# A change to a kernel

A Trainium2 kernel in raw Bass. Each change is traced through the code before it is run; then its result is given, and at the end why.

## The inputs

From the reference program:

~~~python
D_MODEL = 1024
BATCH = 1
SEQ = 256
DEPTH = 2
N_MIXERS = 4
HEAD_DIM = 64
N_HEADS = D_MODEL // HEAD_DIM
ROPE_THETA = 10000.0
RMS_EPS = 1e-6
NEG_INF = -1e30
ATTN_QBLOCK = 128
MOBA_BLOCK = 256
MOBA_TOPK = 3
MOBA_QCHUNK = 32
MLA_HEADS = N_HEADS
MLA_Q_LORA = 3 * D_MODEL // 8
MLA_KV_LORA = D_MODEL // 4
MLA_NOPE = HEAD_DIM
MLA_ROPE = HEAD_DIM // 2
MLA_V = HEAD_DIM
DIL_GROUPS = ((128, 1), (512, 4), (2048, 16))
DIL_HEADS = N_HEADS
DIL_BLOCK = 128
SB_HEADS = N_HEADS
SB_QBLOCK = 128
D_FF = ((8 * D_MODEL // 3 + 255) // 256) * 256
CONV_WIDTH = 3
CHUNK = 64
N_MIXERS_2 = 2
POOL_WINDOWS = (2, 4, 8, 16)
POOL_GROUPS = len(POOL_WINDOWS)
POOL_GW = D_MODEL // POOL_GROUPS
N_HEADS_2 = 16
HEAD_DIM_2 = D_MODEL // N_HEADS_2
LEFT_CHUNKS = 8
BAND_CHUNKS = LEFT_CHUNKS + 1
BAND = BAND_CHUNKS * CHUNK
REL_CLIP = 256
D_FF_2 = 2816
CONV_W = 3
N_A = (DEPTH + 1) // 2
N_B = DEPTH // 2
EPS = 1e-6
_drawn_inputs = setup_inputs
def setup_inputs(seed=0):
    out = dict(first_inputs(seed))
    for name, value in second_inputs(seed + 1).items():
        if name != "x":
            out[name + "_2"] = value
    return out
def setup_inputs(seed=0):
    import zlib
    import numpy as np
    out = dict(_drawn_inputs(seed))
    spreads = {}
    factors = {'norm_mix': 4.531,
     'b_q_norm': 8.0,
     'b_kv_norm': 8.0,
     'ffn_conv_b': 3.134,
     'mix_norm_2': 3.622,
     'ffn_norm_2': 3.356,
     'pool_b_2': 2.757,
     'attn_q_norm_2': 8.0,
     'attn_k_norm_2': 8.0,
     'attn_rel_bias_2': 5.712,
     'ffn_conv_b_2': 4.837}
    for name, (base, spread) in spreads.items():
        noise = np.random.default_rng([zlib.crc32(name.encode()), seed]).standard_normal(out[name].shape)
        drawn = base * np.exp(spread * noise) if base else spread * noise
        out[name] = jnp.asarray(drawn.astype(out[name].dtype))
    for name, factor in factors.items():
        out[name] = (out[name] * factor).astype(out[name].dtype)
    return out
~~~

## The kernel

This version passes the check below. Parts that the changes do not touch are left out, as marked.

~~~python
from contextlib import ExitStack
import numpy as np
import concourse.bass as bass
from concourse import mybir
F32 = mybir.dt.float32
F32R = mybir.dt.float32r
I32 = mybir.dt.int32
ALU = mybir.AluOpType
ACT = mybir.ActivationFunctionType
AX_X = mybir.AxisListType.X
S, D, KD = 256, 1024, 8
NF = 22
# ... lines 13 to 79 left out
def build(nc, dram, out):
    plan, first = unit_plan()
    N_UNITS = len(plan)
    with ExitStack() as ctx:
# ... lines 84 to 110 left out
        s_tp, s_pt, s_av, s_oh, s_ol = sem("s_tp"), sem("s_pt"), sem("s_av"), sem("s_oh"), sem("s_ol")
# ... lines 112 to 125 left out
        xx, xx_on = (x_mem[:, at:at + 2 * KD * S].rearrange("p (k w s) -> p k w s", k=KD, w=2) for at in (0, 56))
# ... lines 127 to 150 left out
        ox = sb("ox", [128, KD, 2, S], F32R, att_mem)
# ... lines 152 to 177 left out
        bank = [two_banks[i // 2][:, i % 2, :] for i in range(4)]
# ... lines 179 to 204 left out
        def unit(n):
            _, _, nk, w = plan[n]
            r = n % RING
            at = place(n)
            return (whi[r][:, at].rearrange("p (k n) -> p k n", k=nk),
                    wlo[r][:, at].rearrange("p (k n) -> p k n", k=nk))
        def place(n):
            _, _, nk, w = plan[n]
            on = 8 if first[DD] <= n < first[DD] + 12 else 0
            return slice(on, on + nk * w)
# ... lines 215 to 238 left out
        HALVES = ((0, slice(0, 128)), (1, slice(128, 384)))
# ... lines 240 to 252 left out
        def n_pair(s, j):
            return 8 * MIX[s] + j + 1
# ... lines 255 to 268 left out
        def av_bank(s, j):
            if s == B:
                return bk(s, 3)
            return bk(s, {A: (1, 3, 3, 2), DD: (3, 1, 3, 2)}[s][j // 2])
        def sync_program(e):
# ... lines 274 to 277 left out
            def load_bias(g):
# ... lines 279 to 281 left out
                elif g >= 2:
                    e.wait_ge(s_msk, n_pair(DD, 2 * (g - 2) + 1))
# ... lines 284 to 287 left out
            def load_quarter(n, q):
                at = slice(512 * q, 512 * q + 512)
                e.dma_start(raw[n][:, at], dram["a_first"][n, q]).then_inc(s_first[n][q], 16)
# ... lines 291 to 323 left out
        def tensor_program(e):
# ... lines 325 to 345 left out
            def across(n, b, k, a, kk, start, stop):
                wh, wl = unit(n)
                po = b[:, :].rearrange("p (m s) -> p m s", m=2)
                for m in range(2):
                    sl = slice(m * 128, (m + 1) * 128)
# ... lines 351 to 353 left out
            def block_wide(n, po, m, k, a, kk, start, stop):
                wh, wl = unit(n)
                sl = slice(m * 128, (m + 1) * 128)
# ... lines 357 to 461 left out
            def scores(s, j, heads):
                if j == 0:
                    e.wait_ge(s_rc, COL[s])
                elif j >= 2:
                    e.wait_ge(s_pt, n_pair(s, j - 2))
# ... lines 467 to 472 left out
            def transposes(s, j):
                e.wait_ge(s_nrm, n_pair(s, j))
                if s == B:
                    e.wait_ge(*((s_pt, n_pair(s, j - 1)) if j else (s_qre, 2)))
# ... lines 477 to 482 left out
            def values(s, j):
                b = av_bank(s, j)[:, 256 * (j % 2):256 * (j % 2) + 256]
                e.wait_ge(s_pt, n_pair(s, j))
                if s == B:
                    if j == 0:
                        e.wait_ge(s_ve, 4)
                    elif j % 2 == 0:
                        e.wait_ge(s_ol, n_pair(s, j - 1))
# ... lines 491 to 498 left out
                for h, q, c in ((0, 0, 0), (0, 1, 1), (1, 1, 2)):
                    for a in range(2):
                        o = slice(64 * a, 64 * a + 64)
                        col = slice((2 * j + a) * 64, (2 * j + a) * 64 + 64)
                        last = e.matmul(b[o, q * 128:(q + 1) * 128], vv[:, h, col], pt[:, a, c * 128:(c + 1) * 128],
                                        start=(h == 0), stop=(c != 1), skip_group_check=True)
                last.then_inc(s_av, 1)
            def project_01(s, u, ks):
                for k in ks:
# ... lines 508 to 510 left out
                    e.wait_ge(s_ol, n_pair(s, k))
                    for c in range(2):
                        last = across(u + c, bk(s, c), k, ox, k, k == 0, k == KD - 1)
                        if k == KD - 1:
                            last.then_inc(s_used, 1)
            def project(s, u, c, ks):
                if ks[0] == 0:
                    weights_here(u + c)
                    if s == B and c == 2:
                        e.wait_ge(s_msk, n_pair(s, 7))
                    else:
                        e.wait_ge(s_pt, n_pair(s, 4 + c))
                for k in ks:
                    last = across_wide(u + c, out_banks(c), k, ox, k, k == 0, k == KD - 1)
                if ks[-1] == KD - 1:
                    last.then_inc(s_used, 1)
            def heads_mixer(s):
# ... lines 528 to 536 left out
                def high(i, h, k):
# ... lines 538 to 546 left out
                    sl = slice(h * 128, (h + 1) * 128)
# ... lines 548 to 550 left out
                def low(i, h, k):
# ... lines 552 to 558 left out
                    sl = slice(h * 128, (h + 1) * 128)
                    return e.matmul(slot_bank(s, i, h)[:, :], x_of(s)[:, k, 0, sl], wl[:, k % 4, :], start=False,
                                    stop=k == KD - 1, skip_group_check=True)
                def high_high(i, h, k, at=slice(0, 512)):
                    wh, _ = unit(u + 2 * i + k // 4)
                    e.matmul(slot_bank(s, i, h)[:, at], x_of(s)[:, k, 0, h * 128:(h + 1) * 128], wh[:, k % 4, at],
                             start=k == 0, stop=False, skip_group_check=True)
                def low_high(i, h, k, at=slice(0, 512)):
                    wh, _ = unit(u + 2 * i + k // 4)
                    e.matmul(slot_bank(s, i, h)[:, at], x_of(s)[:, k, 1, h * 128:(h + 1) * 128], wh[:, k % 4, at],
                             start=False, stop=False, skip_group_check=True)
                def high_low(i, h, k, at=slice(0, 512)):
                    _, wl = unit(u + 2 * i + k // 4)
                    return e.matmul(slot_bank(s, i, h)[:, at], x_of(s)[:, k, 0, h * 128:(h + 1) * 128], wl[:, k % 4, at],
                                    start=False, stop=k == KD - 1, skip_group_check=True)
                LEFT, RIGHT = slice(0, 256), slice(256, 512)
# ... lines 575 to 656 left out
                def quarter(i, h, part):
# ... lines 658 to 660 left out
                    if part == 0:
# ... lines 662 to 667 left out
                        if s == A and i >= 4 and h == 1:
                            e.wait_ge(s_ol, n_pair(s, 2 * i - 7))
# ... lines 670 to 682 left out
                def turn_over(g):
                    e.wait_ge(s_ng, g + 1)
                    for q in range(2):
                        b = turn_bank(s, g, q)
                        if q == 1 and g >= 2:
                            e.wait_ge(s_ol, n_pair(s, 2 * g - 3))
                        for c in range(2):
                            at = q * 256 + c * 128
                            for h in range(2):
                                last = e.transpose(b[:, c * 256 + h * 128:c * 256 + (h + 1) * 128],
                                                   nkq[:, h, at:at + 128], ident)
# ... lines 694 to 700 left out
                def four_scores(g):
                    e.wait_ge(s_nat, n_kh(g, 1))
                    if g:
                        e.wait_ge(s_pt, n_pair(s, 2 * g - 1))
                    q, k = qT[g % 2], kT[g % 2]
                    for c in range(2):
                        for q0, k1 in ((0, 128), (128, 256)):
                            for t in range(4):
                                p = slice(32 * t, 32 * t + 32)
# ... lines 710 to 808 left out
            def latent_mixer():
                s = B
                u = first[B]
                def latent_half(i, h):
# ... lines 813 to 816 left out
                    sl = slice(h * 128, (h + 1) * 128)
# ... lines 818 to 848 left out
                def channels(n, b, col, nk, kk, at, parts=(0, 1)):
                    wh, wl = unit(n)
                    po = b[:, :].rearrange("p (m s) -> p m s", m=2)
                    for m in parts:
                        sl = slice(col + m * 128, col + (m + 1) * 128)
                        for k in range(nk):
                            last = three(po[:, m, :], wh[:, k, sl], wl[:, k, sl], ox[:, kk + k, 0, :],
                                         ox[:, kk + k, 1, :], m == 0 and k == 0, k == nk - 1)
# ... lines 857 to 866 left out
                def value_block(h, c):
                    n = u + 5 + 3 * c
                    wh, wl = unit(n)
                    sl = slice(h * 128, (h + 1) * 128)
# ... lines 871 to 876 left out
                    for k in range(2):
                        last = three(bk(s, 2 + h)[:, :], ox[:, 6 + k, 0, sl], ox[:, 6 + k, 1, sl], wh[:, k, :],
                                     wl[:, k, :], k == 0, k == 1)
                    last.then_inc(s_used if h == 1 else s_vp, 1)
                def query_rope(h):
                    n = u + 6
                    wh, wl = unit(n)
                    sl = slice(h * 128, (h + 1) * 128)
# ... lines 885 to 888 left out
                    for k in range(3):
                        last = three(bk(s, h)[:, :], ox[:, 3 + k, 0, sl], ox[:, 3 + k, 1, sl], wh[:, k, :], wl[:, k, :],
# ... lines 891 to 900 left out
                def turn_query_rope():
                    e.wait_ge(s_rope, 2)
                    for b in range(4):
                        for h in range(2):
                            at = (b % 2) * 256 + h * 128
                            last = e.transpose(TB[:, b // 2, at:at + 128], qrn[:, h, b * 128:(b + 1) * 128], ident)
                        if b % 2:
                            last.then_inc(s_qrt, 1)
                def group_scores(g):
# ... lines 910 to 915 left out
                    for j in (2 * g, 2 * g + 1):
                        if g:
                            e.wait_ge(s_msk, n_pair(s, j - 2))
                        for q0, q1, k1 in blocks:
                            for a in range(2):
                                p = slice(64 * a, 64 * a + 64)
                                e.matmul(score_banks(s, j)[:, a, q0:q0 + k1], qn[p, j, q0:q1], kn[p, j, 0:k1],
                                         start=(q0 == 0), stop=False, skip_group_check=True)
                    for q0, q1, k1 in blocks:
                        for t in range(4):
                            p = slice(32 * t, 32 * t + 32)
# ... lines 927 to 929 left out
                def rows(c, *ks):
                    for k in ks:
                        if k == 0:
                            weights_here(u + 10 + c)
                            e.wait_ge(*((s_qne, 4) if c == 0 else (s_msk, n_pair(s, 7))))
                        e.wait_ge(s_ol, n_pair(s, k))
                        last = across(u + 10 + c, out_bank(s, c), k, ox, k, k == 0, k == KD - 1)
# ... lines 937 to 999 left out
            def pool_mixer():
# ... lines 1001 to 1017 left out
                def linear(g):
# ... lines 1019 to 1021 left out
                    for k in (2 * g, 2 * g + 1):
                        x_here(s, k)
                        for h in range(2):
                            sl = slice(h * 128, (h + 1) * 128)
# ... lines 1026 to 1035 left out
                for g in range(NG):
                    b = bk(s, g)
                    e.wait_ge(s_zz, g + 1)
                    for m in range(2):
                        ch = slice(g * 256 + m * 128, g * 256 + (m + 1) * 128)
# ... lines 1041 to 1053 left out
        def scalar_program(e):
# ... lines 1055 to 1058 left out
            def hi(n):
# ... lines 1060 to 1065 left out
                e.activation(whi[n % RING][:, place(n)], raw[n % RAW][:, 0:nk * w], ACT.Copy).then_inc(s_hi, 1)
            def split_x(s, k):
                e.activation(x_of(s)[:, k, 0, :], xT[:, k, :], ACT.Copy, scale=gain_of(s, k)).then_inc(s_xh, 1)
# ... lines 1069 to 1118 left out
                        split_x(s, 6 + m)
            def high_sums(s):
                e.wait_ge(s_fs, LAYER[s] + 1)
                e.activation(sx[:, 0, :], ssum[:, 0, :], ACT.Copy).then_inc(s_sh, 1)
            def ffn(s, func):
                u = first[s]
                L = LAYER[s]
                cw = lambda tap, f: vcol("conv_w", (L * 3 + tap) * NF + f)
                cb = lambda f: vcol("conv_b", L * NF + f)
                def finish(i):
                    e.wait_ge(s_hb, n_ff(s, i))
                    e.activation(hx[:, 2 * i:2 * i + 2, 0, :], hb[:, :, :], ACT.Copy).then_inc(s_hh, 1)
                for i in range(11):
                    g, ct = gp[i % 2], cts[i % 2]
                    e.wait_ge(s_used, u + 2 * i + 1)
                    e.activation(g[:, :, 2:S + 2], ffn_banks(s, 2 * i)[:, :, 256:512], ACT.Copy).then_inc(s_gl, 1)
                    if i:
                        finish(i - 1)
                    e.wait_ge(s_gr, n_ff(s, i))
                    for m in range(2):
                        e.activation(ct[:, m, :], g[:, m, 0:S], ACT.Identity, scale=cw(0, 2 * i + m),
                                     bias=cb(2 * i + m)).then_inc(s_tap, 1)
                    hi(u + 2 * i + 5)
                    e.wait_ge(s_used, u + 2 * i + 2)
                    e.activation(ubs[i % 2][:, :, :], ffn_banks(s, 2 * i + 1)[:, :, 256:512], ACT.Copy).then_inc(s_ul, 1)
                    e.wait_ge(s_conv, n_ff(s, i))
                    e.activation(ct[:, :, :], ct[:, :, :], func).then_inc(s_act, 1)
                    hi(u + 2 * i + 6)
                finish(10)
                def halves(c):
                    m = 1 if c == 3 else 2
                    e.activation(rtmp[:, 0:m, :], ffn_banks(s, 2 + c)[:, 0:m, 256:512], ACT.Copy).then_inc(s_rl, 1)
                for q in range(9):
                    hi(u + 22 + q + 5)
                    if q % 3 == 2:
                        if s == F3 and q > 2:
                            e.wait_ge(s_res, n_res(s, q // 3 - 1))
                        e.wait_ge(s_used, u + 22 + q + 1)
                        halves(q // 3)
                        if s != F3:
                            next_input(s + 1, q // 3)
                if s == F3:
                    e.wait_ge(s_res, n_res(s, 2))
                e.wait_ge(s_half, L + 1)
                halves(3)
                if s != F3:
                    last_input(s + 1)
                    hi(u + 38)
            def exp_table():
                e.activation(small[:, 0, 8:9], ident[:, 0:1], ACT.Exp)
            def exponentials(s, j):
                sc, low, lsum = scs[j % 4], stat(1, j), stat(2, j)
                e.wait_ge(s_msk, n_pair(s, j))
                for a in range(2):
                    for h, sl in HALVES:
                        last = e.activation(sc[:, a, sl], sc[:, a, sl], ACT.Exp, scale=-1.0,
                                            bias=low[:, 2 * h + a:2 * h + a + 1],
                                            accum_out=lsum[:, 2 * h + a:2 * h + a + 1])
                last.then_inc(s_exp, 1)
            def weights_turned(s, j):
                e.wait_ge(s_tp, n_pair(s, j))
                if j >= 2:
                    e.wait_ge(s_av, n_pair(s, j - 2))
                e.activation(pts[j % 2][:, :, :], turned_banks(s, j)[:, :, 0:384],
                             ACT.Copy).then_inc(s_pt, 1)
            def outputs_hi(s, j):
                e.wait_ge(s_av, n_pair(s, j + 1))
                e.activation(ox[:, j:j + 2, 0, :], av_bank(s, j).rearrange("p (c s) -> p c s", c=2),
                             ACT.Copy).then_inc(s_oh, 2)
            def mixer_end(s, u):
                def split_pair(c):
                    e.wait_ge(s_res, n_res(s, c))
                    split_x(s + 1, 2 * c)
                    split_x(s + 1, 2 * c + 1)
                hi(u + 5)
                split_pair(0)
                split_pair(1)
                squares(s + 1, 0)
                squares(s + 1, 1)
                hi(u + 6)
                split_pair(2)
                squares(s + 1, 2)
                split_pair(3)
                squares(s + 1, 3)
                high_sums(s + 1)
                hi(u + 7)
                hi(u + 8)
            def heads_mixer(s):
                u = first[s]
                def half_here(i, h):
                    if h == 0:
                        e.wait_ge(s_h0, n_h0(s, i))
                    else:
                        e.wait_ge(s_used, u + 2 * i + 2)
                def natural(g, h):
                    half_here(KQ_SLOT[g], h)
                    e.wait_ge(s_rc, COL[s])
                    if g:
                        e.wait_ge(s_turn, n_turn(s, 2 * g - 1))
                    e.activation(nkq[:, h, :], slot_bank(s, KQ_SLOT[g], h)[:, :], ACT.Copy,
                                 scale=rcol[:, h:h + 1]).then_inc(s_cp, 1)
                    e.wait_ge(s_cp, n_kh(g, h))
                    if g:
                        e.wait_ge(s_hsq, g)
                    e.activation(hsq[:, h, :], nkq[:, h, :], ACT.Square).then_inc(s_ac, 1)
                def value(p, h):
                    half_here(V_SLOT[p], h)
                    e.wait_ge(s_rc, COL[s])
                    e.activation(vv[:, h, p * 512:(p + 1) * 512], slot_bank(s, V_SLOT[p], h)[:, :], ACT.Copy,
                                 scale=rcol[:, h:h + 1]).then_inc(s_vv, 1)
                def turned_over(g):
                    for part, t in ((1, kT), (0, qT)):
                        dst = t[g % 2]
                        e.wait_ge(s_turn, n_turn(s, 2 * g + 1 - part))
                        if g >= 2:
                            e.wait_ge(s_sc, n_pair(s, 2 * (g - 2) + 1))
                        kw = {"scale": (small[:, 10, 0:1] if part == 0 else vcol("k_norm", 0))}
                        e.activation(dst[:, :, :].rearrange("p c s -> p (c s)"),
                                     turn_bank(s, g, 1 - part)[:, :], ACT.Copy, **kw).then_inc(s_te, 1)
                if s == A:
                    hi(u + 5)
                    value(0, 0)
                    value(0, 1)
                    hi(u + 6)
                    hi(u + 7)
                    hi(u + 8)
                    exponentials(s, 0)
                    exponentials(s, 1)
                    hi(u + 9)
                    weights_turned(s, 0)
                    weights_turned(s, 1)
                    hi(u + 10)
                    outputs_hi(s, 0)
                    hi(u + 11)
                    exponentials(s, 2)
                    exponentials(s, 3)
                    hi(u + 12)
                    weights_turned(s, 2)
                    weights_turned(s, 3)
                    outputs_hi(s, 2)
# ... lines 1259 to 1267 left out
                    outputs_hi(s, 4)
# ... lines 1269 to 1273 left out
                    outputs_hi(s, 6)
                    e.wait_ge(s_vec, 16)
                else:
                    e.activation(small[:, 10, 0:1], vcol("q_norm", 0), ACT.Copy, scale=0.125)
# ... lines 1278 to 1298 left out
                    outputs_hi(s, 0)
# ... lines 1300 to 1309 left out
                    outputs_hi(s, 2)
# ... lines 1311 to 1318 left out
                    outputs_hi(s, 4)
# ... lines 1320 to 1324 left out
                    outputs_hi(s, 6)
                mixer_end(s, u + 12)
            def latent_mixer():
# ... lines 1328 to 1345 left out
                def latents_kv():
                    for h in range(2):
                        e.activation(krn[:, h, :], bk(s, h)[:, 256:288], ACT.Copy,
                                     scale=rcol[:, h:h + 1]).then_inc(s_kr, 1)
                    e.wait_ge(s_ly, 1)
                    for h in range(2):
                        e.activation(cc[:, h, 384:640], bk(s, h)[:, 0:256], ACT.Copy,
                                     scale=ly[:, 2 + h:3 + h]).then_inc(s_cc, 1)
                def latents_q():
                    e.wait_ge(s_ly, 2)
                    for h in range(2):
                        e.activation(cc[:, h, 0:384], bk(s, 2 + h)[:, 0:384], ACT.Copy,
                                     scale=ly[:, h:h + 1]).then_inc(s_cc, 1)
                LT = [TB[:, 0, 0:256], TB[:, 1, 0:256], SB[:, 1, 0:256]]
                def latent_hi(t, c):
                    gain = vcol("b_q_norm", c) if c < 3 else vcol("b_kv_norm", c - 3)
                    e.wait_ge(s_lt, t + 1)
                    e.activation(ox[:, 3 + c, 0, :], LT[t % 3], ACT.Copy, scale=gain).then_inc(s_ch, 1)
                def key_rope():
                    e.wait_ge(s_lt, 3)
                    e.activation(krt[:, :], LT[2], ACT.Copy).then_inc(s_krt, 1)
                def keys(b):
                    if b < 3:
                        e.wait_ge(s_kn, b + 1)
                    else:
                        e.wait_ge(s_used, u + 5)
                    e.activation(kn[:, 2 * b:2 * b + 2, :].rearrange("p c s -> p (c s)"), bk(s, b % 2)[:, :],
                                 ACT.Copy).then_inc(s_kne, 1)
                def value_block(h, c):
                    if h == 1:
                        e.wait_ge(s_used, u + 6 + 3 * c)
                    else:
                        e.wait_ge(s_vp, c + 1)
                    e.activation(vv[:, h, c * 512:(c + 1) * 512], bk(s, 2 + h)[:, :],
                                 ACT.Copy).then_inc(s_ve, 1)
                def queries(b):
                    if b % 2:
                        e.wait_ge(s_used, u + 8 + 2 * (b // 2))
                    else:
                        e.wait_ge(s_qn, b // 2 + 1)
                    e.activation(qn[:, 2 * b:2 * b + 2, :].rearrange("p c s -> p (c s)"),
                                 bk(s, (2, 3, 2, 2)[b])[:, :], ACT.Copy).then_inc(s_qne, 1)
                def query_rope(q):
                    e.wait_ge(s_qrt, q + 1)
                    e.activation(qr[:, 2 * q:2 * q + 2, :].rearrange("p c s -> p (c s)"), TB[:, q, :],
                                 ACT.Copy).then_inc(s_qre, 1)
                hi(u + 5)
                exp_table()
                squares_kv(0)
                squares_kv(1)
                hi(u + 6)
                latents_kv()
                latent_hi(0, 3)
                latent_hi(1, 4)
                squares_q(0)
                key_rope()
                squares_q(1)
                keys(0)
                keys(1)
                latents_q()
                keys(2)
                latent_hi(3, 0)
                latent_hi(4, 1)
                latent_hi(5, 2)
                keys(3)
                hi(u + 7)
                hi(u + 8)
                value_block(0, 0)
                value_block(1, 0)
                hi(u + 9)
                queries(0)
                hi(u + 10)
                queries(1)
                query_rope(0)
                query_rope(1)
                hi(u + 11)
                value_block(0, 1)
                exponentials(s, 0)
                queries(2)
                exponentials(s, 1)
                weights_turned(s, 0)
                exponentials(s, 2)
                value_block(1, 1)
                weights_turned(s, 1)
                exponentials(s, 3)
                outputs_hi(s, 0)
                queries(3)
                weights_turned(s, 2)
                exponentials(s, 4)
                weights_turned(s, 3)
                exponentials(s, 5)
                outputs_hi(s, 2)
                weights_turned(s, 4)
                exponentials(s, 6)
                weights_turned(s, 5)
                exponentials(s, 7)
                outputs_hi(s, 4)
                weights_turned(s, 6)
                hi(u + 12)
                weights_turned(s, 7)
                hi(u + 13)
                outputs_hi(s, 6)
                hi(u + 14)
                mixer_end(s, u + 10)
            def pool_mixer():
                s = POOL
                u = first[s]
                e.wait_ge(s_rc, COL[s])
                for g in range(NG):
                    b = bk(s, g)
                    if g < 3:
                        e.wait_ge(s_pp, g + 1)
                    else:
                        e.wait_ge(s_used, u + 1)
                    for h in range(2):
                        last = e.activation(zz[:, h, g * 256:(g + 1) * 256], b[:, h * 256:(h + 1) * 256], ACT.Copy,
                                            scale=ra[:, 2 + h:3 + h])
                    last.then_inc(s_zz, 1)
                def average(k):
                    g, m = k // 2, k % 2
                    e.wait_ge(s_zw, g + 1)
                    done = e.activation(pu[:, k, :], bk(s, g)[:, m * 256:(m + 1) * 256], ACT.Identity,
                                        scale=vcol("pool_scale", k), bias=bs[:, k:k + 1])
                    if m == 1:
                        done.then_inc(s_uu, 1)
                def averages(g):
                    average(2 * g)
                    average(2 * g + 1)
                def split_pair(g):
                    e.wait_ge(s_res, n_res(s, g))
                    split_x(F2, 2 * g)
                    split_x(F2, 2 * g + 1)
                averages(0)
                average(2)
                split_pair(0)
                average(3)
                squares(F2, 0)
                split_pair(1)
                averages(2)
                squares(F2, 1)
                split_pair(2)
                averages(3)
                squares(F2, 2)
                split_pair(3)
                squares(F2, 3)
                high_sums(F2)
                hi(u + 5)
            def hi_quarter(n, q):
                at = slice(512 * q, 512 * q + 512)
                e.wait_ge(s_first[n][q], 16)
                last = e.activation(whi[n][:, at], raw[n][:, at], ACT.Copy)
                last.then_inc(s_hi if q == 3 else s_hq, 1)
            e.dma_start(raw[0][:, 0:512], dram["a_first"][0, 0]).then_inc(s_first[0][0], 16)
            e.wait_ge(s_ones, 1)
            e.activation(small[:, 0, 8:9], ones[:, 0:1], ACT.Exp)
            for k in range(KD):
                e.wait_ge(s_x[k if k < 2 else k // 2 + 1], 16)
                split_x(A, k)
                hi_quarter(k // 4, k % 4)
                if k == 1:
                    squares(A, 0)
# ... lines 1507 to 1513 left out
            for part in range(2):
                for h in range(2):
                    last = e.activation(sx[:, part, h * 128:(h + 1) * 128], ident, ACT.Copy,
# ... lines 1517 to 1528 left out
        def vector_program(e):
# ... lines 1530 to 1535 left out
            def lo(n):
# ... lines 1537 to 1540 left out
                e.tensor_tensor(wlo[n % RING][:, place(n)], raw[n % RAW][:, 0:nk * w],
                                whi[n % RING][:, place(n)].bitcast(F32), ALU.subtract).then_inc(s_lo, 1)
            def split_x(s, k):
                e.wait_ge(s_xh, n_x(s, k))
                e.scalar_tensor_tensor(out=x_of(s)[:, k, 1, :], in0=xT[:, k, :], scalar=gain_of(s, k),
                                       in1=x_of(s)[:, k, 0, :].bitcast(F32), op0=ALU.mult,
                                       op1=ALU.subtract).then_inc(s_xl, 1)
# ... lines 1548 to 1587 left out
            def low_sums(s):
                e.wait_ge(s_sh, LAYER[s] + 1)
                e.tensor_tensor(sx[:, 1, :], ssum[:, 0, :], sx[:, 0, :].bitcast(F32), ALU.subtract).then_inc(s_hs, 1)
# ... lines 1591 to 1596 left out
            def norm_parts(s, col):
# ... lines 1598 to 1600 left out
                e.tensor_tensor(rr[:, 1, 0:2], col, rr[:, 0, 0:2].bitcast(F32), ALU.subtract).then_inc(s_rr, 1)
# ... lines 1602 to 1663 left out
            def ffn(s):
# ... lines 1665 to 1679 left out
                def low(i):
                    e.wait_ge(s_hh, n_ff(s, i))
                    e.tensor_tensor(hx[:, 2 * i:2 * i + 2, 1, :], hb[:, :, :],
                                    hx[:, 2 * i:2 * i + 2, 0, :].bitcast(F32), ALU.subtract).then_inc(s_hl, 1)
# ... lines 1684 to 1704 left out
                        kept(e.scalar_tensor_tensor(out=ct[:, m, :], in0=g[:, m, 1:S + 1], scalar=cw(1, 2 * i + m),
                                                    in1=ct[:, m, :], op0=ALU.mult, op1=ALU.add))
                    for m in range(2):
                        e.wait_ge(s_dv, own["n"] - 1 + m)
                        last = e.scalar_tensor_tensor(out=ct[:, m, :], in0=g[:, m, 2:S + 2], scalar=cw(2, 2 * i + m),
                                                      in1=ct[:, m, :], op0=ALU.mult, op1=ALU.add)
                    last.then_inc(s_conv, 1)
                    e.wait_ge(s_ul, n_ff(s, i))
                    summed = e.tensor_tensor(ub[:, :, :], ffn_banks(s, 2 * i + 1)[:, :, 0:256], ub[:, :, :], ALU.add)
                    if s == F3:
                        kept(summed)
                        after_own()
                        summed = e.tensor_tensor(ub[:, :, :], ub[:, :, :], rbb, ALU.mult)
                    summed.then_inc(s_ub, 1)
                    lo(n + 5)
                product(10)
                lo(u + 26)
                low(10)
                for q in range(9):
                    lo(u + 22 + q + 5)
                    if q % 3 == 2:
                        residual(s, q // 3, u + 22 + q)
                        if s != F3:
                            next_input(s + 1, q // 3)
                residual_6(s)
                if s != F3:
                    split_x(s + 1, 6)
                    if s + 1 == POOL:
                        fold(ssum, s_add, n_add(POOL, 2))
                        e.wait_ge(s_sq6, 1)
                        e.tensor_tensor(ssum[:, 0, :], ssum[:, 0, :], sq[:, 0, :], ALU.add).then_inc(s_fold, 1)
                        fold(ssum2, s_add2, 2)
                        e.wait_ge(s_sq6, 2)
                        e.tensor_tensor(ssum2[:, 0, :], ssum2[:, 0, :], sq2[:, 0, :], ALU.add).then_inc(s_fold, 1)
                    lo(u + 36)
                residual_7(s)
                if s != F3:
                    split_x(s + 1, 7)
                    if s + 1 != POOL:
                        add_squares(s + 1, 3)
                    if s + 1 in FOLD:
                        e.wait_ge(s_add, n_add(s + 1, 3))
                        e.tensor_tensor(ssum[:, 0, :], ssum[:, 0, :], ssum[:, 1, :], ALU.add).then_inc(s_fold, 1)
                    if s + 1 != POOL:
                        lo(u + 37)
            def shifted(s, j, scale, mask):
                sc, low = scs[j % 4], stat(1, j)
                e.wait_ge(s_sc, n_pair(s, j))
                if j >= 4:
                    e.wait_ge(s_tp, n_pair(s, j - 4))
                for a in range(2):
                    for h, sl in HALVES:
                        last = e.tensor_tensor_reduce(sc[:, a, sl], score_banks(s, j)[:, a, sl], mask[:, a, sl], -scale, 3e38, ALU.add,
                                                      ALU.min, low[:, 2 * h + a:2 * h + a + 1])
                last.then_inc(s_msk, 1)
            def normalize(s, j):
                sc, lsum, linv = scs[j % 4], stat(2, j), stat(3, j)
                e.wait_ge(s_exp, n_pair(s, j))
                kept(e.reciprocal(linv, lsum))
                after_own()
                for a in range(2):
                    for h, sl in HALVES:
                        last = e.tensor_scalar(sc[:, a, sl], sc[:, a, sl], linv[:, 2 * h + a:2 * h + a + 1], None,
                                               ALU.mult)
                last.then_inc(s_nrm, 1)
            def outputs_lo(s, j):
# ... lines 1771 to 1776 stand in the diff
                lo(u + 5)
                split_x(s + 1, 0)
                split_x(s + 1, 1)
                residual(s, 2, u + 2)
                split_x(s + 1, 2)
                split_x(s + 1, 3)
                add_squares(s + 1, 1)
                lo(u + 6)
                split_x(s + 1, 4)
                split_x(s + 1, 5)
                add_squares(s + 1, 2)
                residual(s, 3, u + 3)
                split_x(s + 1, 6)
                split_x(s + 1, 7)
                add_squares(s + 1, 3)
                fold_sums(s + 1)
                low_sums(s + 1)
                lo(u + 7)
            def heads_mixer(s):
                u = first[s]
                def begin():
                    norm_col(s)
                    if s == A:
                        norm_parts(s, rcol)
                        lo(u + 3)
                def row_tables():
                    e.wait_ge(s_row, 1)
                    e.wait_ge(s_sin, 16)
                    by = TB[:, 0, 0:S]
                    e.tensor_tensor(cosr, cst("cos0"), by, ALU.mult)
                    e.tensor_tensor(sinr, sin0[:, :], by, ALU.mult)
                    kept(e.scalar_tensor_tensor(out=minus, in0=sin0[:, :], scalar=-1.0, in1=by, op0=ALU.mult,
                                                op1=ALU.mult))
                    after_own()
                def rotated(g, h):
                    i = KQ_SLOT[g]
                    ps = slot_bank(s, i, h)[:, :].rearrange("p (c s) -> p c s", c=2)
                    dst = (kT, qT)[h][g % 2]
                    if h == 0:
                        e.wait_ge(s_h0, n_h0(s, i))
                    else:
                        e.wait_ge(s_used, u + 2 * i + 2)
                    if g >= 2:
                        e.wait_ge(s_sc, n_pair(s, 2 * (g - 2) + 1))
                    if g or h:
                        e.wait_ge(s_nat, n_kh(g, h) - 1)
                    e.tensor_tensor(rtmp[:, 0, :], ps[:, 1, :], minus, ALU.mult)
                    e.tensor_tensor(rtmp[:, 1, :], ps[:, 0, :], sinr, ALU.mult)
                    e.tensor_tensor(dst[:, :, :], ps, cosrr, ALU.mult).then_inc(s_ev, 1)
                    e.wait_ge(s_ev, n_kh(g, h))
                    e.tensor_tensor(dst[:, :, :], dst[:, :, :], rtmp[:, :, :], ALU.add).then_inc(s_nat, 1)
                def head_scales(g):
                    ss, vs, ys, tt = (small[:, q, :] for q in (7, 8, 9, 11))
                    e.wait_ge(s_ac, 2 * g + 2)
                    e.tensor_reduce(ss, hsq[:, :, :].rearrange("p t (h d) -> p (t h) d", d=64), AX_X,
                                    ALU.add).then_inc(s_hsq, 1)
                    e.wait_ge(s_hsq, g + 1)
                    kept(e.tensor_scalar(vs, ss, 1.0 / 64, EPS, ALU.mult, ALU.add))
                    kept(rsqrt(vs, ys, tt))
                def scaled(g):
                    after_own()
                    ys = small[:, 9, :]
                    n16 = nkq[:, :, :].rearrange("p t (h d) -> p (t h) d", d=64)
                    e.tensor_tensor(n16, n16, ys.unsqueeze(2).to_broadcast([128, 16, 64]), ALU.mult).then_inc(s_ng, 1)
                def normed(g):
# ... lines 1842 to 1853 left out
                if s == A:
# ... lines 1855 to 1870 left out
                    outputs_lo(s, 0)
# ... lines 1872 to 1880 left out
                    outputs_lo(s, 2)
# ... lines 1882 to 1889 left out
                    outputs_lo(s, 4)
# ... lines 1891 to 1895 left out
                    outputs_lo(s, 6)
                    e.wait_ge(s_vec, 16)
                else:
# ... lines 1899 to 1912 left out
                    outputs_lo(s, 0)
# ... lines 1914 to 1921 left out
                    outputs_lo(s, 2)
# ... lines 1923 to 1928 left out
                    outputs_lo(s, 4)
# ... lines 1930 to 1935 left out
                    outputs_lo(s, 6)
                mixer_end(s, u + 12)
            def latent_mixer():
                s = B
                u = first[B]
                def latent_norm(part):
                    at = slice(2 * part, 2 * part + 2)
                    e.wait_ge(s_lsq, 4 - 2 * part)
                    kept(e.tensor_scalar(lv[:, at], tcol[:, at], 1.0 / (256 if part else 384), EPS, ALU.mult, ALU.add))
                    kept(rsqrt(lv[:, at], lt[:, at], rt))
                    after_own()
                    e.tensor_tensor(ly[:, at], lt[:, at], rcol, ALU.mult).then_inc(s_ly, 1)
                LT = [TB[:, 0, 0:256], TB[:, 1, 0:256], SB[:, 1, 0:256]]
                def latent_lo(t, c):
                    gain = vcol("b_q_norm", c) if c < 3 else vcol("b_kv_norm", c - 3)
                    e.wait_ge(s_ch, t + 1 if t < 2 else t)
                    e.scalar_tensor_tensor(out=ox[:, 3 + c, 1, :], in0=LT[t % 3], scalar=gain,
                                           in1=ox[:, 3 + c, 0, :].bitcast(F32), op0=ALU.mult,
                                           op1=ALU.subtract).then_inc(s_cl, 1)
                def key_rope():
                    tmp = rtmp[:, :, 0:32]
                    e.wait_ge(s_kr, 2)
                    e.tensor_tensor(tmp[:, :, 0:16], krn[:, :, 16:32], sin1[:, :, 0:16], ALU.mult)
                    kept(e.tensor_tensor(tmp[:, :, 16:32], krn[:, :, 0:16], sin1[:, :, 16:32], ALU.mult))
                    after_own()
                    kept(e.tensor_tensor(krn[:, :, :], krn[:, :, :], cos1, ALU.mult))
                    after_own()
                    for h in range(2):
                        last = e.tensor_tensor(kr4[:, h, :, :], krn[:, h, :].unsqueeze(1).to_broadcast([128, 4, 32]),
                                               tmp[:, h, :].unsqueeze(1).to_broadcast([128, 4, 32]), ALU.add)
                    last.then_inc(s_krr, 1)
                def query_rope(h):
                    ps = bk(s, h)[:, :].rearrange("p (h d) -> p h d", d=32)
                    tm = scs[h][:, :, :].rearrange("p a k -> p (a k)")[:, 0:512]
                    tm3 = tm.rearrange("p (h d) -> p h d", d=32)
                    q3 = qrn[:, h, :].rearrange("p (h d) -> p h d", d=32)
                    wide = lambda x, at, n: x[:, h, at:at + n].unsqueeze(1).to_broadcast([128, 16, n])
                    if h == 0:
                        e.wait_ge(s_qr, 1)
                    else:
                        e.wait_ge(s_used, u + 7)
                    e.tensor_tensor(tm3[:, :, 0:16], ps[:, :, 16:32], wide(sin1, 0, 16), ALU.mult)
                    e.tensor_tensor(tm3[:, :, 16:32], ps[:, :, 0:16], wide(sin1, 16, 16), ALU.mult)
                    kept(e.tensor_tensor(q3, ps, wide(cos1, 0, 32), ALU.mult))
                    after_own()
                    e.tensor_tensor(qrn[:, h, :], qrn[:, h, :], tm, ALU.add).then_inc(s_rope, 1)
                def pair(j):
                    shifted(s, j, 96 ** -0.5, mask0)
                norm_col(s)
                lo(u + 4)
                latent_norm(1)
                key_rope()
                latent_lo(0, 3)
                latent_lo(1, 4)
                lo(u + 5)
                latent_norm(0)
                lo(u + 6)
                latent_lo(3, 0)
                latent_lo(4, 1)
                latent_lo(5, 2)
                lo(u + 7)
                lo(u + 8)
                query_rope(0)
                query_rope(1)
                lo(u + 9)
                lo(u + 10)
                pair(0)
                pair(1)
                normalize(s, 0)
                pair(2)
                normalize(s, 1)
                pair(3)
                normalize(s, 2)
                lo(u + 11)
                normalize(s, 3)
                outputs_lo(s, 0)
                pair(4)
                pair(5)
# ... lines 2014 to 2020 stand in the diff
                outputs_lo(s, 4)
                lo(u + 12)
                lo(u + 13)
                outputs_lo(s, 6)
                lo(u + 14)
                mixer_end(s, u + 10)
            def pool_gains():
                v = lambda name: vec[:, VEC_AT[name]:VEC_AT[name] + 8]
                e.tensor_tensor(gg, v("norm_final"), v("mix_norm_2"), ALU.mult)
                e.tensor_tensor(bs, v("pool_b"), v("pool_scale"), ALU.mult)
                e.memset(gain2[:, :, 0:1], 1.0)
                last2 = vec[:, VEC_AT["norm_final"] + 6:VEC_AT["norm_final"] + 8].unsqueeze(2)
                e.tensor_tensor(gain2[:, :, 1:2], last2, last2, ALU.mult).then_inc(s_gg, 1)
                e.wait_ge(s_gg, 1)
            def pool_mixer():
                s = POOL
                u = first[s]
                e.wait_ge(s_sum, s + 1)
                sums = SB[:, 0, 0:4].rearrange("p (h w) -> p h w", h=2)
                e.tensor_scalar(va[:, 0:2], sums[:, :, 0], 1.0 / D, EPS, ALU.mult, ALU.add)
                kept(e.tensor_scalar(va[:, 2:4], sums[:, :, 1], 1.0 / D, None, ALU.mult))
                after_own()
                kept(e.scalar_tensor_tensor(out=va[:, 2:4], in0=va[:, 0:2], scalar=EPS, in1=va[:, 2:4], op0=ALU.mult,
                                            op1=ALU.add))
                rsqrt(va, ra, ta).then_inc(s_rc, 1)
                norm_parts(s, ra[:, 0:2])
                norm_diag(s)
                norm_row(s, 0)
                e.wait_ge(s_rb, ROW[s])
                e.wait_ge(s_xh, n_x(s, KD - 1))
                def normed(*chunks):
                    for k in chunks:
                        kept(e.scalar_tensor_tensor(out=xT[:, k, :], in0=xT[:, k, :], scalar=vcol("norm_final", k),
                                                    in1=rb[:, :], op0=ALU.mult, op1=ALU.mult))
                def averages(g):
                    xp = xT[:, 2 * g:2 * g + 2, :]
                    e.wait_ge(s_uu, g + 1)
                    after_own()
                    e.tensor_tensor(xp, xp, pu[:, 2 * g:2 * g + 2, :], ALU.add).then_inc(s_res, 1)
                normed(0, 1, 2)
                averages(0)
                normed(3)
                split_x(F2, 0)
                split_x(F2, 1)
                averages(1)
                normed(4, 5)
                split_x(F2, 2)
                split_x(F2, 3)
                normed(6, 7)
                averages(2)
                add_squares(F2, 1)
                split_x(F2, 4)
                split_x(F2, 5)
                averages(3)
                add_squares(F2, 2)
                split_x(F2, 6)
                split_x(F2, 7)
                lo(u + 3)
                add_squares(F2, 3)
                fold_sums(F2)
                low_sums(F2)
                lo(u + 4)
            e.memset(ones[:, :], 1.0).then_inc(s_ones, 1)
            e.memset(ones_r[:, :].bitcast(F32), 1.0).then_inc(s_ones_r, 1)
            def lo_quarter(n, q):
                at = slice(512 * q, 512 * q + 512)
# ... lines 2087 to 2090 left out
                e.tensor_tensor(wlo[n][:, at], raw[n][:, at], whi[n][:, at].bitcast(F32),
                                ALU.subtract).then_inc(s_lo if q == 3 else s_lq, 1)
# ... lines 2093 to 2155 left out
    return tuple(np.tile(f(ang).astype(np.float32), (4, 1)) for f in (np.cos, np.sin))
# ... lines 2157 to 2173 left out
    both = []
# ... lines 2175 to 2177 left out
    return np.ascontiguousarray(np.stack(both, 1), dtype=np.float32)
# ... lines 2179 to 2233 left out
~~~

## The check

Each version is built for the chip and then run in the instruction-level simulator with its race detector on. The run must end, and the outputs must be finite and agree with the reference within bounds. A version can fail by a data race, a semaphore race, a deadlock, NaN or inf, wrong values, a read of memory that it has not written, or a refusal by the build. The simulator fills memory that was never written with NaN and refuses most reads of bytes that still belong to an earlier tile. The race detector takes semaphore waits and drains, with what follows from them, as order. Queue order serves between TensorE's matmuls and transposes, except in the row-tile case below; on another engine it does not order a compute instruction's write after an earlier compute instruction's read, whatever the distance. It also counts as data races, when nothing orders them, two engines on one PSUM bank and 32-partition quadrant, reads included; two matmuls from different row tiles of one tiling mode into one bank and quadrant; and two Pool instructions in which different Q7 cores both read or both write the same 16 partitions, the cores being counted from each operand's start partition. A wait on an engine's compute instruction covers its earlier compute instructions. Most reads of SBUF or PSUM bytes last written under another tensor's name are refused, padding included.

## Change 1, to the kernel above

~~~diff
--- before.py
+++ after.py
@@ -1771,6 +1771,11 @@
                 e.wait_ge(s_oh, n_pair(s, j + 1))
                 e.tensor_tensor(ox[:, j:j + 2, 1, :], av_bank(s, j).rearrange("p (c s) -> p c s", c=2),
                                 ox[:, j:j + 2, 0, :].bitcast(F32), ALU.subtract).then_inc(s_ol, 2)
+            def output_lo(s, j):
+                at = slice(256 * (j % 2), 256 * (j % 2) + 256)
+                e.wait_ge(s_oh, n_pair(s, j - j % 2 + 1))
+                e.tensor_tensor(ox[:, j, 1, :], av_bank(s, j)[:, at], ox[:, j, 0, :].bitcast(F32),
+                                ALU.subtract).then_inc(s_ol, 1)
             def mixer_end(s, u):
                 residual(s, 0, u)
                 residual(s, 1, u + 1)
@@ -2014,7 +2019,8 @@
                 normalize(s, 4)
                 pair(6)
                 normalize(s, 5)
-                outputs_lo(s, 2)
+                output_lo(s, 2)
+                output_lo(s, 3)
                 pair(7)
                 normalize(s, 6)
                 normalize(s, 7)
~~~

### Trace

1. Hunk one adds `output_lo(s, j)`: it waits `s_oh >= n_pair(s, j - j % 2 + 1)`, reads half a PSUM bank `av_bank(s, j)[:, at]` and `ox[:, j, 0, :]`, writes `ox[:, j, 1, :]`, and increments `s_ol` by 1. Hunk two, in the latent mixer (s = B), replaces `outputs_lo(s, 2)` by `output_lo(s, 2)` and `output_lo(s, 3)`, between `normalize(s, 5)` and `pair(7)`.

2. Shapes. `av_bank(B, j)` is `bk(s, 3)`, 512 fp32 columns. For j=2, `at` = 0:256; for j=3, `at` = 256:512. `values` writes pair j into `[256 * (j % 2) : +256]`, the same halves. `ox` is [128, 8, 2, 256], so `ox[:, 2, 1, :]` is [128, 256], matching. The old form viewed the bank as "p (c s)" with c = j, j+1: the same mapping. Values are the same.

3. Operand legality. in0 is PSUM, in1 is SBUF bitcast to F32, and the output is F32R in SBUF. One PSUM tensor input is within the Trainium skill's limit for VectorE. The dtypes are those of the removed call. `ox[:, j, 0, :].bitcast(F32)` has the form used in `latent_lo`, `ox[:, 3 + c, 0, :].bitcast(F32)`. Legal.

4. Wait value. n_pair(s, j) = 8*MIX[s] + j + 1. For j=2: 2 - 0 + 1 = 3, giving base+4. For j=3: 3 - 1 + 1 = 3, giving base+4. `outputs_hi(s, 2)` increments `s_oh` by 2, from base+2 to base+4. Both calls therefore follow the ScalarE copy that wrote `ox[:, 2:4, 0, :]`, which itself waited `s_av >= n_pair(s, 3)`, so both pairs' matmuls had finished.

5. Semaphore count. Previously `s_ol` rose from base+2 to base+4 in one step; now it goes base+3, then base+4. Total per mixer stays 8. Both increments come from compute instructions of VectorE, whose queue the skill gives as strict FIFO, so they arrive in order and no other increment can satisfy base+3.

6. Who waits on `s_ol`? `values(B, j)` for j even and nonzero: `s_ol >= n_pair(s, j - 1)`. For j=4 that is n_pair(3) = base+4, which needs both halves. So the matmul for pair 4, rewriting bank 3, starts after both reads. Closed by `e.wait_ge(s_ol, n_pair(s, j - 1))`.

7. Does anything get released early at base+3? `rows(c, k)` waits `s_ol >= n_pair(s, k)`: for k=2, base+3; for k=3, base+4. Previously k=2 passed only at base+4. Now `across` with k=2 reads `ox[:, 2, 0, :]` and `ox[:, 2, 1, :]`, both complete at base+3: the low half by `output_lo(2)`, the high half by `s_oh`, which VectorE had awaited. Data is sound.

8. Can the early release create a bank conflict? `rows` writes `out_bank(s, c)`, while `output_lo(s, 3)` still reads bank `bk(s, 3)`. If out_bank were that bank, a conflict would arise, but pair 4's values would also corrupt it during accumulation over k = 0..7; the accumulator must outlive later `values` writes to bk(s, 3). The row c=0 starts after `(s_qne, 4)`, the final `queries(3)` evacuation, and c=1 after `s_msk` of pair 7; the `out_bank` definition is left out, yet this accumulator cannot share bk(s, 3) with values j=4..7 if the passing result is right.

9. Another early release: could the matmul with k=2 overwrite something whose old reader was ordered only by base+4? `across` writes only `out_bank`, already written at k=0 and k=1. The first-use waits stand at k == 0, so the k=2 wait carries no bank guard. The weights wait also stands at k == 0.

10. Does any ox overlay matter? `ox[:, 3..7]` in B holds latents earlier: `ox[:, 3 + c, ...]` for c up to 4, read by `channels`, `value_block` and `query_rope`. `output_lo(s, 3)` writes `ox[:, 3, 1, :]`, last read by the query units. Is that order kept? It follows s_oh of `outputs_hi(s, 2)`, after `s_av` of pair 3, on TensorE after those reads; `queries(3)` also precedes it on ScalarE. The removed write to the same bytes stood at the same position.

11. VectorE neighbours: two instructions touch disjoint ox slices, both read bank 3. `pair(7)` waits its own semaphore, s_sc, and writes `scs[3]`; no new dependency. Deadlock: `output_lo(3)` needs nothing beyond `output_lo(2)`, so no cycle.

12. Later users see base+4 unchanged: `outputs_lo(s, 4)` then gives base+6. Riskiest access is the `output_lo(s, 3)` PSUM read against TensorE's next writes to bank 3; `e.wait_ge(s_ol, n_pair(s, j - 1))` at base+4 closes it. The forecast is a pass.

Verdict before the run: it passes the check (chance of passing: 93 in 100).

### Result

The version passed the check. It also gave the right result on a Trainium2 chip.

## Why change 1 passed

A near version failed with a data race:

~~~text
PsumBankConflict: PSUM bank conflict (core 0): Activation READ(banks1) and the earlier PE WRITE(banks1) both use PSUM bank 3, partitions 0-31, and nothing orders them: the earlier instruction is PE instruction #2290 and engine Activation is only synchronized with PE instructions through #2285.
Prior Instruction I-7251 :  PE Matmult out=[dt.float32@banks1_set+896:[[1024, 64], [1, 128]]] in=[dt.float32@pt1_set+256:[[768, 128], [1, 128]], dt.float32@vv_set+1408:[[2048, 128], [1, 64]]] start_tensor_calc=False stop_tensor_calc=True tile_size=(128, 64) tile_position=(0, 0) 
[cut]
~~~

From that version to this one:

~~~diff
--- before.py
+++ after.py
@@ -1186,8 +1186,4 @@
                 e.activation(ox[:, j:j + 2, 0, :], av_bank(s, j).rearrange("p (c s) -> p c s", c=2),
                              ACT.Copy).then_inc(s_oh, 2)
-            def output_hi(s, j):
-                at = slice(256 * (j % 2), 256 * (j % 2) + 256)
-                e.wait_ge(s_av, n_pair(s, j))
-                e.activation(ox[:, j, 0, :], av_bank(s, j)[:, at], ACT.Copy).then_inc(s_oh, 1)
             def mixer_end(s, u):
                 def split_pair(c):
@@ -1439,6 +1435,5 @@
                 weights_turned(s, 3)
                 exponentials(s, 5)
-                output_hi(s, 2)
-                output_hi(s, 3)
+                outputs_hi(s, 2)
                 weights_turned(s, 4)
                 exponentials(s, 6)
@@ -1779,5 +1774,5 @@
             def output_lo(s, j):
                 at = slice(256 * (j % 2), 256 * (j % 2) + 256)
-                e.wait_ge(s_oh, n_pair(s, j))
+                e.wait_ge(s_oh, n_pair(s, j - j % 2 + 1))
                 e.tensor_tensor(ox[:, j, 1, :], av_bank(s, j)[:, at], ox[:, j, 0, :].bitcast(F32),
                                 ALU.subtract).then_inc(s_ol, 1)
@@ -2024,6 +2019,6 @@
                 normalize(s, 4)
                 pair(6)
+                normalize(s, 5)
                 output_lo(s, 2)
-                normalize(s, 5)
                 output_lo(s, 3)
                 pair(7)
~~~

The place most easily broken is PSUM bank 3, which pairs 2 and 3 share, since `av_bank(B, j)` is `bk(s, 3)` for every j. Reading one half while TensorE still writes the other half is a conflict on the same bank and quadrant, even though the columns differ.

Here `outputs_hi(s, 2)` waits `s_av` at `n_pair(s, j + 1)`, so pair 3's matmuls are finished before ScalarE reads. `output_lo` waits `e.wait_ge(s_oh, n_pair(s, j - j % 2 + 1))`, base+4 for both halves, which follows that copy. The next writer, `values(B, 4)`, waits `s_ol` at `n_pair(s, 3)` = base+4, after both VectorE reads.

The near version's `output_hi(s, j)` waited only `n_pair(s, j)`. For j=2 that left pair 3's matmuls free to write bank 3 during the read. The message fits: an Activation read of bank 3 against a PE write at offset 896 = 512 + 384, which is column 384 of that bank, in the odd pair's half. The names `pt1_set` and `vv_set+1408` fit pair 3, h = 1, a = 0; that the reader was `output_hi(s, 2)` is likely, since the reading instruction is cut. The bank rule comes from the check and the PSUM page of the Trainium skill.

The trace in hindsight. Steps 4 and 6 decided it: both halves wait for base+4 of `s_oh`, and the next writer waits for base+4 of `s_ol`. Step 10 has the range right: "latents earlier: `ox[:, 3 + c, ...]` for c up to 4" covers `ox[:, 3..7]`, as the code has it.

Step 8 rested on the left-out `out_bank` and inferred it from the passing result; step 10's order also leans partly on left-out TensorE lines. The pass settles these doubts for the simulator, and the chip's right result agrees.

To carry over. When a paired PSUM read is split into halves, check that each half's wait still covers the matmuls writing the other half of the same bank, and that the bank's next writer waits for the last half read.
